# A change to a kernel

A Trainium2 kernel in Tile. Each change is traced through the code before it is run; then its result is given, and at the end why.

## The inputs

From the reference program:

~~~python
D_MODEL = 1024
BATCH = 1
SEQ = 2048
DEPTH = 1
DEC_BATCH = 8
DEC_SEQ = 1
PAST_LEN = 16384
PAGE_SIZE = 128
EPS = 1e-6
D_LRU = D_MODEL
LRU_BLOCKS = 8
LRU_BW = D_LRU // LRU_BLOCKS
LRU_C = 8.0
CONV_W = 4
GLA_HEADS = 4
GLA_DV = D_MODEL // GLA_HEADS
GLA_DK = GLA_DV // 2
GLA_RANK = 16
GLA_TAU = 16.0
GLA_CHUNK = 64
D_GLA = GLA_HEADS * GLA_DV
D_MIX = D_LRU + D_GLA
IN_SIZES = (D_LRU, D_LRU, GLA_HEADS * GLA_DK, GLA_HEADS * GLA_DK, D_GLA, GLA_RANK, D_GLA)
D_IN = sum(IN_SIZES)
SPLITS = [int(s) for s in np.cumsum(IN_SIZES)[:-1]]
kernel_name = "hymba_rglru_gla_adaln_step"
_drawn_inputs = setup_inputs
def setup_inputs(seed: int = 0) -> dict:
    key = jax.random.key(seed)
    ks = jax.random.split(key, 24)
    nrm = lambda k, s, sc: jax.random.normal(k, s, jnp.float32) * sc
    u = jax.random.uniform(ks[14], (DEPTH, D_LRU), jnp.float32, 0.9, 0.999)
    s = u ** (1.0 / LRU_C)
    lru_lambda = jnp.log(s) - jnp.log1p(-s)
    return {
        "x_prompt": nrm(ks[0], (BATCH, SEQ, D_MODEL), 1.0),
        "x_sample": nrm(ks[1], (DEC_BATCH, DEC_SEQ, D_MODEL), 1.0),
        "state_lru_h": nrm(ks[2], (DEPTH, DEC_BATCH, D_LRU), 0.5),
        "state_lru_conv": nrm(ks[3], (DEPTH, DEC_BATCH, CONV_W - 1, D_LRU), 1.0),
        "state_gla": nrm(ks[4], (DEPTH, DEC_BATCH, GLA_HEADS, GLA_DK, GLA_DV), 1.0),
        "c_prompt": nrm(ks[5], (BATCH, D_MODEL), 1.0),
        "c_sample": nrm(ks[6], (DEC_BATCH, D_MODEL), 1.0),
        "g_norm": 1.0 + nrm(ks[7], (DEPTH, D_MODEL), 0.02),
        "w_ada": nrm(ks[8], (DEPTH, D_MODEL, 3 * D_MODEL), 0.5 * D_MODEL ** -0.5),
        "b_ada": nrm(ks[9], (DEPTH, 3 * D_MODEL), 0.02),
        "w_in": nrm(ks[10], (DEPTH, D_MODEL, D_IN), D_MODEL ** -0.5),
        "conv_w": nrm(ks[11], (DEPTH, CONV_W, D_LRU), CONV_W ** -0.5),
        "conv_b": nrm(ks[12], (DEPTH, D_LRU), 0.02),
        "w_gate_x": nrm(ks[13], (DEPTH, LRU_BLOCKS, LRU_BW, LRU_BW), LRU_BW ** -0.5),
        "b_gate_x": nrm(ks[15], (DEPTH, D_LRU), 0.02),
        "w_gate_a": nrm(ks[16], (DEPTH, LRU_BLOCKS, LRU_BW, LRU_BW), LRU_BW ** -0.5),
        "b_gate_a": nrm(ks[17], (DEPTH, D_LRU), 0.02),
        "lru_lambda": lru_lambda,
        "w_gla_g2": nrm(ks[18], (DEPTH, GLA_RANK, GLA_HEADS * GLA_DK), GLA_RANK ** -0.5),
        "b_gla_g2": nrm(ks[19], (DEPTH, GLA_HEADS * GLA_DK), 0.02),
        "g_gla_norm": 1.0 + nrm(ks[20], (DEPTH, GLA_HEADS, GLA_DV), 0.02),
        "w_out": nrm(ks[21], (DEPTH, D_MIX, D_MODEL), D_MIX ** -0.5),
        "g_final": 1.0 + nrm(ks[22], (D_MODEL,), 0.02),
    }
def setup_inputs(seed=0):
    import zlib
    import numpy as np
    out = dict(_drawn_inputs(seed))
    spreads = {}
    factors = {'b_gate_x': 8.0, 'b_gate_a': 8.0, 'b_gla_g2': 5.926, 'g_gla_norm': 8.0, 'g_final': 2.796}
    for name, (base, spread) in spreads.items():
        noise = np.random.default_rng([zlib.crc32(name.encode()), seed]).standard_normal(out[name].shape)
        drawn = base * np.exp(spread * noise) if base else spread * noise
        out[name] = __import__('jax').numpy.asarray(drawn.astype(out[name].dtype))
    for name, factor in factors.items():
        out[name] = (out[name] * factor).astype(out[name].dtype)
    return out
~~~

## The kernel

This version passes the check below. Parts that the changes do not touch are left out, as marked.

~~~python
import heapq
from contextlib import ExitStack, contextmanager
import concourse.bass as bass
import concourse.tile as tile
from concourse import mybir
from concourse._compat import with_exitstack
F32 = mybir.dt.float32
F32R = mybir.dt.float32r
I32 = mybir.dt.int32
AF = mybir.ActivationFunctionType
OP = mybir.AluOpType
P = 128
D = 1024
KT = D // P
T = 2048
TH = T // 2
NS = 8
H = 4
DK = 128
DV = 256
RANK = 16
EPS = 1e-6
XA, ZA, Q0, K0, V0, GLR, ZG = 0, 1024, 2048, 2560, 3072, 4096, 4112
R_BADA, R_GN, R_CONV, R_H0, R_CW, R_CB, R_BX, R_BA, R_LAM, R_GG, R_BG2 = (
    0, 3, 4, 28, 36, 40, 41, 42, 43, 44, 45)
NROW = 46
KM = 16
PAD, PAD_XP = 16, 32
SEGS = (((0, 512), (512, 512)), ((0, 384), (384, 384), (768, 264)))
HEADS = (3, 0, 1, 2)
LRU_TILES = ((0,), (1, 2), (3, 4), (5, 6, 7))
CTS = (8, 0)
B11, T2, T1, B21, T3, B22, T4 = range(7)
A11, S2, S1, A12, S3, S4, A22 = range(7)
def dram(ap, off, pattern):
    return bass.AP(tensor=ap.tensor, offset=ap.offset + off, ap=pattern)
@with_exitstack
def hybrid_kernel(ctx, tc, i, o):
    nc = tc.nc
    V, S, G, PE, SP = nc.vector, nc.scalar, nc.gpsimd, nc.tensor, nc.sync
    const = ctx.enter_context(tc.tile_pool(name="const", bufs=1))
    dpool = ctx.enter_context(tc.tile_pool(name="dpool", bufs=1, space=bass.MemoryType.DRAM))
    psum = ctx.enter_context(tc.tile_pool(name="psum", bufs=1, space=bass.MemoryType.PSUM))
    def acc():
        return psum.tile([P, 512], F32, tag="acc", name="acc", bufs=4)
    def tps():
        return psum.tile([P, 512], F32, tag="tp", name="tp", bufs=2)
    mixd = dpool.tile([16, P, 16, P], F32, tag="mixd", name="mixd")
# ... lines 49 to 54 stand in the diff
    cp = p1.enter_context(tc.tile_pool(name="cp", bufs=1))
    hnp = p1.enter_context(tc.tile_pool(name="hnp", bufs=1))
    wp = p1.enter_context(tc.tile_pool(name="wp", bufs=2))
    xp = p1.enter_context(tc.tile_pool(name="xp", bufs=2))
    xp.tile([P, PAD_XP], F32, name="pad", bufs=1)
    jp = xp.tile([P, 512], I32, tag="f512", name="jp")[:, :P]
    G.iota(jp, pattern=[[1, P]], base=0, channel_multiplier=-1)
    V.tensor_scalar(ident, jp, 0.0, None, op0=OP.is_equal)
    stT = const.tile([P, KT, 20], F32, name="stT")
    mixs = const.tile([P, 16, NS], F32, name="mixs")
    sel4 = const.tile([P, NS], F32, name="sel4")
    sel2 = const.tile([P, 2, NS], F32, name="sel2")
    for n in range(2):
        V.tensor_tensor(sel2[:, n], ident[:, 32 * n:32 * n + NS], ident[:, 64 + 32 * n:64 + 32 * n + NS], op=OP.add)
    V.tensor_tensor(sel4, sel2[:, 0], sel2[:, 1], op=OP.add)
    mask = cp.tile([P, 1, P], F32, name="mask")
    V.tensor_scalar(mask[:, 0], jp, 0.0, None, op0=OP.is_ge)
    jc = cp.tile([P, 1], I32, name="jc")
    V.tensor_copy(jc, jp[:, 0:1])
    am = cp.tile([P, 4, P], F32, name="am")
    V.memset(am, 0.0)
    amh = cp.tile([P, 4, P], F32R, name="amh")
    aml = cp.tile([P, 4, P], F32R, name="aml")
    vecT = cp.tile([P, KT, NROW], F32, name="vecT")
    sc = cp.tile([P, KT, 32], F32, tag="sc", name="sc")
    V.memset(sc, 0.0)
    Gm = cp.tile([P, KT, 9], F32, name="Gm")
    Sh = cp.tile([P, KT, 9], F32, name="Sh")
    gsc = cp.tile([P, KT], F32, name="gsc")
    hbx = cp.tile([P, KT], F32, name="hbx")
    hba = cp.tile([P, KT], F32, name="hba")
    lc2 = cp.tile([P, KT], F32, name="lc2")
    lc4 = cp.tile([P, KT], F32, name="lc4")
    St = [cp.tile([P, DV], F32, name=f"S{h}") for h in range(H)]
    xac = cp.tile([P, KT, 3], F32, name="xac")
    hc = cp.tile([P, KT], F32, name="hc")
    g2s = cp.tile([P, H * DK], F32R, name="g2s")
    S.copy(g2s, am)
    last = {}
    @contextmanager
    def in_order(sp=False):
        traced = nc.cur_bb.bb.instructions
        before = {id(x) for x in traced}
        yield
        for x in list(traced):
            if id(x) in before or x.engine == SP.engine and not sp:
                continue
            if x.engine in last:
                tc.add_manual_dep(x, last[x.engine].name, mybir.DependencyInfo(
                    mybir.DependencyClass.NoSync, mybir.DependencyReason.DATA), reason="in_order")
            last[x.engine] = x
    def rsqrt(pool, out, ss, n, rows, scale):
        y = pool.tile([P, 16], F32, tag="rs_y", name="rs_y", bufs=1)[:rows, :n]
        t = pool.tile([P, 16], F32, tag="rs_t", name="rs_t", bufs=1)[:rows, :n]
        x = pool.tile([P, 16], F32, tag="rs_x", name="rs_x", bufs=1)[:rows, :n]
        V.tensor_scalar(x, ss, scale, EPS, op0=OP.mult, op1=OP.add)
        V.tensor_scalar(t.bitcast(I32), x.bitcast(I32), 1, None, op0=OP.logical_shift_right)
        V.tensor_scalar(y.bitcast(I32), t.bitcast(I32), -1, 0x5F3759DF, op0=OP.mult, op1=OP.add)
        for it in range(3):
            V.tensor_tensor(t, y, y, op=OP.mult)
            V.scalar_tensor_tensor(t, t, -0.5, x, op0=OP.mult, op1=OP.mult)
            V.scalar_tensor_tensor(out if it == 2 else y, t, 1.5, y, op0=OP.add, op1=OP.mult)
    gls = hnp.tile([P, TH + NS], F32R, name="gls")
    for c in (0, 512, TH + NS - 512):
        S.copy(gls[:, c:c + 512], am)
# ... lines 120 to 125 left out
    def squares(pool, xt, m=P, tag="f512", ss=None, j0=0):
        if ss is None:
# ... lines 128 to 140 left out
    def modulate(xt, g, kts):
        c = slice(g * 256, (g + 1) * 256)
        for k2 in range(kts[0], kts[1], 2):
# ... lines 144 to 152 left out
            V.tensor_tensor(hl[:, k2:k2 + 2, c], f, hh[:, k2:k2 + 2, c].bitcast(F32), op=OP.subtract)
# ... lines 154 to 159 left out
    def apply(pt, t0, k, m, low=True):
        c = slice(t0 * P, (t0 + m) * P)
# ... lines 162 to 169 left out
        def lower():
            V.tensor_tensor(l, f, h.bitcast(F32), op=OP.subtract)
        if low:
            lower()
        return lower
    def apply_first(pt, k, split):
        split(1)
# ... lines 177 to 181 left out
        for j, kt in enumerate(k):
            V.tensor_tensor(hl[:, kt, :256], f[:, j], hh[:, kt, :256].bitcast(F32), op=OP.subtract)
        split(1)
    def hn_load(g, now=True):
        xt = []
        for j in range(2):
# ... lines 188 to 196 left out
            xt.append(x)
# ... lines 198 to 207 left out
    def hn_sample():
        c = slice(TH, TH + NS)
        V.tensor_copy(hh[:, :, c], fs)
        V.tensor_tensor(hl[:, :, c], fs, hh[:, :, c].bitcast(F32), op=OP.subtract)
    parts = {}
    stores, splits, loads = [], [], []
    def weights(col, n, k0=0, nk=KT, samples=False, both=None, later=False, pieces=1):
        q = 48 if n == DV else 0
        c = slice(q, q + nk * n)
        if both is None:
# ... lines 218 to 221 left out
        if samples or not known:
            raw = wp.tile([P, 1088], F32, tag="wr", name="wr")[:, :nk * n].rearrange("p (k n) -> p k n", n=n)
            for k in range(0, nk, nk // pieces):
                r = slice(k, k + nk // pieces)
                load = lambda r=r: SP.dma_start(raw[:, r], i["w_in"][
                    0, (k0 + r.start) * P:(k0 + r.stop) * P, col:col + n].rearrange("(k p) n -> p k n", p=P))
                loads.append(load) if k else load()
        split = []
        for k in range(0, nk, nk // pieces):
            r = slice(k, k + nk // pieces)
            split += [lambda r=r: S.copy(hi[:, r], raw[:, r]),
                      lambda r=r: V.tensor_tensor(lo[:, r], raw[:, r], hi[:, r].bitcast(F32), op=OP.subtract)]
        if known:
            SP.dma_start(both[:, :, c].bitcast(F32), parts[col, k0])
        else:
            splits.extend(split)
            if not later:
                split_parts()
            parts[col, k0] = dpool.tile([P, 2, nk * n], F32, tag=f"w{col}_{k0}", name="parts")
            stores.append((parts[col, k0], both[:, :, c].bitcast(F32)))
            if not later:
# ... lines 243 to 273 left out
    def begin_values(tts, kts, first=False):
# ... lines 275 to 284 left out
        for tt in tts:
            value_mm(begun[tt][:, :DV + RANK], slice(tt * P, (tt + 1) * P), wv0, DV + RANK, kts)
    stx = ExitStack()
    st = stx.enter_context(tc.tile_pool(name="start", bufs=1))
# ... lines 289 to 301 left out
    def vectors(a, b, pv=None):
        pv = (tps() if pv is None else pv).rearrange("p (k r) -> p k r", r=64)
# ... lines 304 to 306 left out
    def constants():
# ... lines 308 to 313 left out
        S.activation(la, la, AF.Exp, scale=-1.0)
        S.activation(la, la, AF.Ln, bias=1.0)
        V.tensor_scalar(lb, vecT[:, :, R_LAM], 0.0, None, op0=OP.min)
        V.tensor_tensor(la, lb, la, op=OP.subtract)
        V.tensor_scalar(lc2, la, 4.0, None, op0=OP.mult)
        V.tensor_scalar(lc4, la, -2.0, None, op0=OP.mult)
    def rank_weights():
# ... lines 321 to 327 left out
        V.tensor_tensor(g2r, g2r, g2h.bitcast(F32), op=OP.subtract)
        V.tensor_scalar(g2r, g2r, ml[:48, 0:1], None, op0=OP.mult)
        V.scalar_tensor_tensor(g2s[:48], g2h.bitcast(F32), ml[:48, 1:2], g2r, op0=OP.mult, op1=OP.add)
    with tc.tile_pool(name="ada", bufs=1, side="right") as ap:
        wa = []
        def load_ada(c, kts=(0, 4)):
            for kt in kts:
                for n in range(2):
# ... lines 336 to 338 left out
                    wa.append(w)
# ... lines 340 to 348 left out
        wv0 = [weights(V0 + HEADS[0] * DV, DV + RANK, 0, 4, later=True, pieces=2)]
# ... lines 350 to 354 left out
        wkq0 = [weights(K0 + HEADS[0] * DK, DK, later=True)]
        load_ada(2)
        wv0.append(weights(V0 + HEADS[0] * DV, DV + RANK, 4, 4, later=True))
# ... lines 358 to 361 left out
        wkq0.append(weights(Q0 + HEADS[0] * DK, DK, both=st.tile([P, 2, D], F32R, name="wq"), later=True))
# ... lines 363 to 382 left out
        def ada_end(c, between=None):
# ... lines 384 to 390 left out
            k = slice(2 * c, 2 * c + 2)
# ... lines 392 to 435 left out
    def first_head():
# ... lines 437 to 439 left out
        def evict(tt, ps, low=None):
            hi, lo = vh[tt // 4][:, tt % 4], vl[tt // 4][:, tt % 4]
            S.copy(hi, ps[:, :DV])
            turn48 = low_rank(ps[:, DV:n], slice(0, P), tt * P, st)
            def lower():
                V.tensor_tensor(lo, ps[:, :DV], hi.bitcast(F32), op=OP.subtract)
            if low is None:
                lower()
            else:
                low.append(lower)
            return turn48
        def second(g, u, low=True):
            x = xt0[4 + 2 * g:6 + 2 * g]
            return apply(turn(x, (2 * u, 2 * u + 1)), 4 + 2 * g, (2 * u, 2 * u + 1), 2, low)
        def pair(a, kts):
            for kt in range(*kts):
                for tt in (a, a + 1):
                    if tt not in begun:
                        begun[tt] = acc()
                    value_mm(begun[tt][:, :n], slice(tt * P, (tt + 1) * P), wv0, n, (kt, kt + 1))
        with in_order():
# ... lines 461 to 466 left out
            low = []
            for tt in range(4):
                value_mm(begun[tt][:, :n], slice(tt * P, (tt + 1) * P), wv0, n, (6, KT))
                ranks.append(evict(tt, begun[tt], low))
            for f in low:
                f()
            project_part(pk0, wkq0[0], (6, KT))
            second(0, 0)
            second(0, 1)
# ... lines 476 to 481 left out
            def middle():
                second(0, 2)
                second(0, 3)
                d1.append(gla_decay(0, h, 0, True))
            pq = project(wkq0[1], 0, 512, middle)
            lower = [second(1, u, False) for u in range(2)]
# ... lines 488 to 492 left out
            second(1, 2)
            second(1, 3)
# ... lines 495 to 507 left out
    lp = hp = None
    hpx = ExitStack()
    def open_lp():
        nonlocal lp, hp
        stx.close()
        lp = p1.enter_context(tc.tile_pool(name="lp", bufs=1, reuse_waits="tile"))
        hp = hpx.enter_context(tc.tile_pool(name="hp", bufs=1, reuse_waits="tile"))
    def project(w, c0, n, mid=None):
        hi, lo, _ = w
        ps = acc()
        for kt in range(KT):
            a, b = hh[:, kt, c0:c0 + n], hl[:, kt, c0:c0 + n]
            PE.matmul(ps[:, :n], hi[:, kt], a, start=kt == 0, stop=False)
            PE.matmul(ps[:, :n], hi[:, kt], b, start=False, stop=False)
            PE.matmul(ps[:, :n], lo[:, kt], a, start=False, stop=kt == KT - 1)
            if mid and kt == 3:
                mid()
            if kt % 2:
                drip()
        return ps[:, :n]
    def spill(y, ct, half, c0, n):
        npr = min(n, TH - c0)
        t0 = (half * TH + c0) // P
        (G if half == 1 and ct in LRU_TILES[3][1:] else S).dma_start(
            mixd[t0:t0 + npr // P, :, ct].rearrange("t p c -> p t c"),
            y[:, :npr].rearrange("p (t c) -> p t c", c=P))
        if npr < n:
            V.tensor_copy(mixs[:, ct, :NS], y[:, npr:n])
    pend = []
    clock = [0, 0]
    def after(units, fn, gla=False):
        clock[1] += 1
        heapq.heappush(pend, (clock[0] + units, clock[1], fn, gla))
    def tick(units=1.0):
        clock[0] += units
        while pend and pend[0][0] <= clock[0]:
            heapq.heappop(pend)[2]()
    def flush():
        while pend:
            heapq.heappop(pend)[2]()
    def flush_gla():
        while any(e[3] for e in pend):
            e = min(e for e in pend if e[3])
            pend.remove(e)
            heapq.heapify(pend)
            e[2]()
    def ada_gate():
        pg = acc()
        def step(kt):
            ws = [xp.tile([P, TH + NS], F32, tag="xt", name="xt")[:, :D] for _ in range(2)]
            for n, w in enumerate(ws):
                SP.dma_start(w, i["w_ada"][0, (kt + n) * P:(kt + n + 1) * P, 2 * D:])
            def mm():
                for n in (1, 0):
                    for g in range(4):
                        PE.matmul(pg[32 * g:32 * g + 32, :256], sc[:, kt + n], ws[n][:, g * 256:(g + 1) * 256],
                                  start=kt == 0 and n == 1, stop=kt == KT - 2 and n == 0)
                if kt + 2 < KT:
                    step(kt + 2)
                else:
                    gr = xp.tile([P, 512], F32, tag="f512", name="gr")[:, :256]
                    S.copy(gr, pg[:, :256])
                    SP.dma_start(gated, gr)
                    after(4, out_weights)
            after(3, mm)
        step(0)
    second = []
    def out_weights():
        def begin(q):
            g = hp.tile([P, 2, 256], F32, tag="g", name="g")
            bt = hp.tile([P, 2, 256], F32, tag="t", name="bt")
            SP.dma_start(g, dram(gated, (8 + 32 * q) * 256, [[0, P], [64 * 256, 2], [1, 256]]))
            SP.dma_start(bt, dram(i["b_ada"], 2 * D + q * 256, [[0, P], [512, 2], [1, 256]]))
# ... lines 581 to 593 stand in the diff
            return r
        def one(ops, end):
            if not second and any(e[3] for e in pend):
# ... lines 597 to 623 stand in the diff
        g48 = (pool or gp).tile([P, 48], F32R, tag="g48", name="g48", bufs=4)
        V.tensor_copy(g48[r, :RANK], src)
        V.tensor_copy(g48[r, RANK:2 * RANK], src)
        V.tensor_tensor(g48[r, 2 * RANK:], src, g48[r, :RANK].bitcast(F32), op=OP.subtract)
        q = t0 // P % 4
        def turn48():
            if q == 0:
                pt48[0] = tps()
            PE.transpose(pt48[0][:48, q * P:q * P + m], g48[r].bitcast(F32), ident[r, r])
            if q == 3 or t0 == TH:
                V.tensor_copy(gls[:48, t0 - q * P:t0 + m], pt48[0][:48, :q * P + m])
        return turn48
    pt48 = [None]
    def sample_values(h, w, n):
        n4 = n // 4
        vs = gp.tile([P, DV], F32, tag="os", name="vs")
        ps = acc()
        for kt in range(KT):
            raw = w[kt // 4][2]
            for g in range(4):
                PE.matmul(ps[32 * g:32 * g + NS, :n4], fs[:, kt], raw[:, kt % 4, g * n4:(g + 1) * n4],
                          start=kt == 0, stop=kt == KT - 1)
        for g in range(4):
            r = slice(32 * g, 32 * g + NS)
            (S.copy if g % 2 else V.tensor_copy)(vs[r, :min(n4, DV - g * n4)], ps[r, :min(n4, DV - g * n4)])
        for g in range(4):
            c = slice(g * n4, min((g + 1) * n4, DV))
            SP.dma_start(vsd[h][:, c], vs[32 * g:32 * g + NS, :c.stop - c.start])
        if n > DV:
            r = slice(96, 96 + NS)
            return low_rank(ps[r, DV - 3 * n4:n4], r, TH)
        return lambda: None
    def new_values():
        return [[gp.tile([P, 4, DV], F32R, tag=tag, name=tag, bufs=2) for _ in range(2)] for tag in ("vh", "vl")]
    def values(half, h, w):
        first = h == HEADS[0]
        n = DV + (RANK if first else 0)
        vh, vl = new_values()
        turns = [sample_values(h, w, n)] if half == 1 else []
        for tt in range(8):
            if tt == 4:
                while drips:
                    drip()
            c = slice(tt * P, (tt + 1) * P)
            ps = acc()
            value_mm(ps[:, :n], c, w, n, (0, KT))
            hi, lo = vh[tt // 4][:, tt % 4], vl[tt // 4][:, tt % 4]
            S.copy(hi, ps[:, :DV])
            V.tensor_tensor(lo, ps[:, :DV], hi.bitcast(F32), op=OP.subtract)
            if len(turns) == 3 or tt == 7 and turns:
                turns.pop(0)()
            if first:
                turns.append(low_rank(ps[:, DV:n], slice(0, P), tt * P))
            tick(0.5)
        for f in turns:
            after(1, f, True)
        return vh, vl
    def decay(h, c0, n):
        ps = acc()
        PE.matmul(ps[:, :n], g2s[:, h * DK:(h + 1) * DK], gls[:, c0:c0 + n], start=True, stop=True)
        ps = ps[:, :n]
        b2 = vecT[:, h, R_BG2:R_BG2 + 1]
        xb = gp.tile([P, 512], F32, tag="xb", name="xb", bufs=3)[:, :n]
        e = gp.tile([P, 512], F32, tag="e", name="e", bufs=2)[:, :n]
        S.activation(e, ps, AF.Abs, bias=b2)
        V.tensor_scalar(xb, ps, b2, 0.0, op0=OP.add, op1=OP.min)
        S.activation(e, e, AF.Exp, scale=-1.0)
        S.activation(e, e, AF.Ln, bias=1.0)
        V.tensor_tensor(xb, xb, e, op=OP.subtract)
        return xb
    def gla_decay(half, h, s, begin=None, b=None):
# ... lines 695 to 697 left out
        if b is None:
# ... lines 699 to 710 left out
        V.tensor_tensor(f[:, 1:1 + nch], b3[:, :, 127], b3[:, :, 63], op=OP.subtract)
# ... lines 712 to 716 left out
        V.tensor_tensor(b3, b3, mid[:, :nch, None].to_broadcast([P, nch, P]), op=OP.subtract)
# ... lines 718 to 721 left out
    def gla_qk(half, h, s, wq, wk, dec, pk=None, pq=None):
# ... lines 723 to 725 left out
        if pk is None:
            pk = project(wk, c0, n)
        V.tensor_tensor(e2[:, :npr], pk[:, :npr], e2[:, :npr], op=OP.mult)
        if smp is not None:
            V.tensor_copy(smp[:, 1], pk[:, npr:n])
        tick()
        if pq is None:
            pq = project(wq, c0, n)
        V.scalar_tensor_tensor(e1[:, :npr], pq[:, :npr], DK ** -0.5, e1[:, :npr], op0=OP.mult, op1=OP.mult)
        if smp is not None:
            V.tensor_scalar(smp[:, 0], pq[:, npr:n], DK ** -0.5, None, op0=OP.mult)
        return e1, e2, f, smp
    def gla_start(half, h, s, prep):
# ... lines 739 to 744 left out
        for c in range(nch):
            t = slice(c * P, (c + 1) * P)
            PE.matmul(pa[:, t], ki[:, t], qi[:, t], start=True, stop=True)
        for c in range(nch):
            t = slice(c * P, (c + 1) * P)
# ... lines 750 to 752 left out
        S.copy(amh[:, :nch], am[:, :nch])
        V.tensor_tensor(aml[:, :nch], am[:, :nch], amh[:, :nch].bitcast(F32), op=OP.subtract)
        kT = [xp.tile([P, 512], F32R, tag="f512", name="kTh"), gp.tile([P, 512], F32R, tag="kTl", name="kTl")]
        S.copy(kT[0][:, :nch * P], pk[:, :nch * P])
        V.tensor_tensor(kT[1][:, :nch * P], pk[:, :nch * P], kT[0][:, :nch * P].bitcast(F32), op=OP.subtract)
# ... lines 758 to 762 left out
    def gla_chunk(half, h, s, c, prep, run, v):
# ... lines 764 to 766 left out
        t = slice(c * P, (c + 1) * P)
# ... lines 768 to 791 left out
    def sample_state(h, smp, b0, st, done):
# ... lines 793 to 806 left out
        after(3, lambda: sample_out(h, b0, st, s0, done), True)
# ... lines 808 to 816 left out
        V.tensor_tensor(os_, os_, po, op=OP.add)
# ... lines 818 to 826 left out
        S.activation(z, ps, AF.Tanh, scale=0.5)
        V.scalar_tensor_tensor(z, z, 1.0, ps, op0=OP.add, op1=OP.mult)
        return z
    def gla_out(half, h, s, on, os_, zs):
        c0, n = SEGS[half][s]
        nch = min(n, TH - c0) // P
        for dt in range(2):
# ... lines 834 to 836 left out
            if os_ is not None:
# ... lines 838 to 842 left out
    def gla_head(half, h, wv=None):
# ... lines 844 to 852 left out
        def chunks(s, c):
            nch = min(SEGS[half][s][1], TH - SEGS[half][s][0]) // P
            if c == 0:
                prep[s, "run"] = gla_start(half, h, s, prep[s])
                after(1.5 if half else 1, lambda: chunks(s, 1), True)
                return
            gla_chunk(half, h, s, c - 1, prep[s], prep[s, "run"], v)
            if c < nch:
                after(1, lambda: chunks(s, c + 1), True)
                return
            gla_norm(nch, prep[s, "run"])
            after(2.5 if half else 1 if s + 1 < ns else 2, lambda: finish(s), True)
            if s + 1 < ns:
                after(0, lambda: chunks(s + 1, 0), True)
            elif half == 1:
                SP.dma_start(o[4][0, 0, h], St[h])
        def finish(s):
            if (s, 1) not in zs or (s == 2 and os_[0] is None):
                after(1, lambda: finish(s), True)
                return
            gla_out(half, h, s, prep[s, "run"][1], os_[0] if s == 2 else None, [zs[s, 0], zs[s, 1]])
        def sample(smp, b0):
            sample_state(h, smp, b0, state, lambda: os_.__setitem__(0, state[1]))
# ... lines 876 to 880 left out
        for s in range(ns):
# ... lines 882 to 890 left out
            if s == 0:
                after(2 if h == HEADS[0] else 1, lambda: chunks(0, 0), True)
            tick()
        if half == 1:
            after(1, lambda: sample(prep[2][3], 0), True)
            after(3, lambda: sample(prep[2][3], 4), True)
# ... lines 897 to 907 left out
    def lru_units(half, last_a=None):
        n = TH + half * NS
        n_ = slice(0, n)
        pr = slice(0, TH)
        sm = slice(TH, TH + NS)
        def t_(tag, dt=F32, extra=0):
            return lp.tile([P, TH + NS + extra], dt, tag=tag, name=tag)
        def conv(j, s, xa, cv, xh, xl):
            c0, sn = SEGS[half][s]
            c = slice(c0, c0 + sn)
            cq = slice(c0, min(c0 + sn, TH))
# ... lines 919 to 935 left out
            S.copy(xh[:, c], cv[:, c])
            V.tensor_tensor(xl[:, c], cv[:, c], xh[:, c].bitcast(F32), op=OP.subtract)
        def gates(t, ss):
# ... lines 939 to 942 left out
            for s in ss:
                c0, sn = SEGS[half][s]
                c = slice(c0, c0 + sn)
# ... lines 946 to 970 left out
            res.append(h)
        def out(j, s, h, z):
            if not h:
                after(1, lambda: out(j, s, h, z))
                return
            c0, sn = SEGS[half][s]
            V.scalar_tensor_tensor(z, h[0][:, c0:c0 + sn], 0.5, z, op0=OP.mult, op1=OP.mult)
            spill(z, j, half, c0, sn)
        class Tile:
            pass
        def xa_load(j):
            t = Tile()
            t.j, t.res = j, []
            t.wx = weights(XA + j * P, P)
            wg = lp.tile([P, 2, 2, P], F32R, tag="wg", name="wg", bufs=2)
            t.wgh, t.wgl = wg[:, 0], wg[:, 1]
            if j in parts:
                SP.dma_start(wg.bitcast(F32), parts[j])
                return t
            raw = lp.tile([P, 2, P], F32, tag="wgr", name="wgr")
            SP.dma_start(raw[:, 0], i["w_gate_x"][0, j])
            SP.dma_start(raw[:, 1], i["w_gate_a"][0, j])
            S.copy(t.wgh, raw)
            V.tensor_tensor(t.wgl, raw, t.wgh.bitcast(F32), op=OP.subtract)
            parts[j] = dpool.tile([P, 2, 2, P], F32, tag=f"wg{j}", name="parts")
            SP.dma_start(parts[j], wg.bitcast(F32))
            return t
        def xa_unit(t, s):
            j = t.j
            if s == 0:
                t.xh, t.xl, t.xa, t.cv = t_("xh", F32R, 56), t_("xl", F32R), t_("xa", extra=8), t_("cv")
                if half == 0:
                    V.memset(t.xa[:, :3], 0.0)
                else:
                    V.tensor_copy(t.xa[:, :3], xac[:, j])
            c0, sn = SEGS[half][s]
            ps = project(t.wx, c0, sn)
            S.copy(t.xa[:, 3 + c0:3 + c0 + sn], ps)
            conv(j, s, t.xa, t.cv, t.xh, t.xl)
            tick()
            if last_a is None:
                after(3 if j == LRU_TILES[3][-1] or half == 1 else 2, lambda: gates(t, [s]))
            elif s == len(SEGS[half]) - 1:
                after(3 if j == LRU_TILES[3][-1] else 2, lambda: gates(t, range(s + 1)))
        def za_load(t):
            t.wz = weights(ZA + t.j * P, P)
        def za_unit(t, s):
            c0, sn = SEGS[half][s]
            z = silu2(t.wz, c0, sn)
            after(2, lambda: out(t.j, s, t.res, z))
            tick()
        return xa_load, xa_unit, za_load, za_unit
    def lru(half, js):
        xa_load, xa_unit, za_load, za_unit = lru_units(half)
        ss = range(len(SEGS[half]))
        for j in js:
            t = xa_load(j)
            for s in ss:
                xa_unit(t, s)
            za_load(t)
            for s in ss:
                za_unit(t, s)
    def lru_last_a(js):
        xa_load, xa_unit, za_load, za_unit = lru_units(0)
        xt = [hn_load(0)]
        lru(0, js[:-1])
        t = xa_load(js[-1])
        za_load(t)
        flush_gla()
        xt += [hn_load(1), hn_load(2)]
        for s in range(2):
            xa_unit(t, s)
            za_unit(t, s)
            for g in range(2 * s, 2 * s + 2):
                for k in range(0, KT, 2):
                    drips.append(lambda g=g, k=k: modulate(xt[g], g, (k, k + 2)))
                if g == 0:
                    drips.append(lambda: xt.append(hn_load(3, False)))
                if g == 1:
                    drips.append(lambda: normalize(xp, xt[3]))
        drips.append(hn_sample)
    for k, h in enumerate(HEADS):
        gla_head(0, h, wv0 if k == 0 else None)
        if k == 0:
            ada_gate()
        if k < 3:
            lru(0, LRU_TILES[k])
        else:
            lru_last_a(LRU_TILES[k])
    second.append(1)
    for k, h in enumerate(HEADS):
        gla_head(1, h)
        lru(1, LRU_TILES[k][:1] if k == 3 else LRU_TILES[k])
    flush_gla()
    gpx.close()
    hpx.close()
    mp = ctx.enter_context(tc.tile_pool(name="mp", bufs=1, side="right", reuse_waits="tile"))
    def low(t):
        return t[:, 1].bitcast(F32)
    def hi_part(t, k=slice(0, 4), src=None):
        S.copy(t[:, 0, k], (low(t) if src is None else src)[:, k])
    def lo_part(t, k=slice(0, 4), src=None):
        V.tensor_tensor(t[:, 1, k], (low(t) if src is None else src)[:, k], t[:, 0, k].bitcast(F32), op=OP.subtract)
    wts = {}
    wplace = {}
# ... lines 1076 to 1087 stand in the diff
        return n, (mp if n < 4 else wo).tile([P, 2, 4, P], F32R, tag=f"a{n}", name="a")
    seq = [(0, p) for p in range(8)] + [(1, p) for p in (6, 7, 5, 4, 3, 2, 1, 0)]
    class Pair:
        def __init__(self, n):
            self.n = n
            self.f, self.p = seq[n]
            self.a = [None] * 7
            self.s = {}
        def rows(self, t, q):
            k = CTS[self.f] + 4 * q
            return mixd[2 * self.p + t, :, k:k + 4]
        def new(self, *ops):
            for q in ops:
                self.a[q] = new_a()
        def lo(self, q):
            return low(self.a[q][1])
        def hi(self, q):
            if q in self.s:
                self.new(q)
            hi_part(self.a[q][1], src=self.s.get(q))
        def lower(self, q):
            lo_part(self.a[q][1], src=self.s.get(q))
        def split(self, q):
            self.hi(q)
            self.lower(q)
        def stage(self, q, n):
            self.s[q] = wo.tile([P, 4, P], F32, tag=f"s{n}", name="s")
            return self.s[q]
        def load(self):
            self.a21 = wo.tile([P, 4, P], F32, tag="a21", name="a21")
            self.new(A22, A11, A12)
            SP.dma_start(self.a21, self.rows(1, 0))
            SP.dma_start(self.lo(A22), self.rows(1, 1))
            SP.dma_start(self.lo(A11), self.rows(0, 0))
            SP.dma_start(self.lo(A12), self.rows(0, 1))
        def combos(self, i):
            if i == 0:
                V.tensor_tensor(self.stage(S1, 0), self.a21, self.lo(A22), op=OP.add)
                self.hi(A11)
                V.tensor_tensor(self.stage(S2, 1), self.s[S1], self.lo(A11), op=OP.subtract)
            elif i == 1:
                V.tensor_tensor(self.stage(S3, 2), self.lo(A11), self.a21, op=OP.subtract)
            elif i == 2:
                self.hi(S2)
                self.lower(A11)
            elif i == 3:
                self.lower(S2)
                s = self.s[S4] = self.s[S2]
                V.tensor_tensor(s, self.lo(A12), s, op=OP.subtract)
                self.hi(S1)
            elif i == 4:
                self.split(A12)
                self.hi(S3)
            elif i == 5:
                self.lower(S1)
                self.lower(S3)
                self.hi(S4)
            else:
                self.lower(S4)
                self.split(A22)
        def new_z(self):
            n = self.n
# ... lines 1150 to 1170 left out
        def product(self, q, c=slice(0, 512), done=True):
            if q == 0:
                self.x, self.y, self.zz = acc(), tps(), acc()
            if self.n == 15 and q == T4:
# ... lines 1175 to 1182 left out
            for k in range(4):
                for u, v in ((0, 0), (0, 1), (1, 0)):
                    PE.matmul(ps, t[:, u, k], w[:, v, k, c], start=(q < 3 or ps is own) and (k, u, v) == (0, 0, 0),
                              stop=(k, u) == (3, 1), skip_group_check=True)
            if done:
                free.append(self.a[q][0])
        def sums(self, q, c=slice(0, 512)):
# ... lines 1190 to 1194 left out
            if q == 0:
                self.p1 = wo.tile([P, 1, 512], F32, tag=f"p1{self.n % 2}", name="p1")
                S.copy(self.p1[:, 0], self.x)
                return
            if self.n < 2 and q == 3:
                S.copy(z[:, n], ps)
# ... lines 1201 to 1210 left out
        def square(self, t, c=slice(0, D), n=None):
# ... lines 1212 to 1214 left out
            n = t if n is None else n
# ... lines 1216 to 1218 left out
        def end(self, t):
            V.scalar_tensor_tensor(self.z[t], self.z[t], self.r[:, t:t + 1], gfin, op0=OP.mult, op1=OP.mult)
        def store(self, t):
# ... lines 1222 to 1224 left out
    def inverse_root(sm, ss, m, n, b=None):
        v, y, t = [sm[:m, 4 + 4 * k:4 + 4 * k + n] for k in range(3)]
        if b is None:
# ... lines 1228 to 1233 left out
        V.tensor_tensor(t, y, y, op=OP.mult)
        V.scalar_tensor_tensor(t, t, -0.5, v, op0=OP.mult, op1=OP.mult)
        V.scalar_tensor_tensor(y, t, 1.5, y, op0=OP.add, op1=OP.mult)
        return y
    def last_rows(x, before):
        c = (slice(0, 256), slice(256, 512), slice(512, D))
# ... lines 1240 to 1242 left out
        pairs[14].store(1)
# ... lines 1244 to 1254 left out
        V.scalar_tensor_tensor(z[0], z[0], y, gfin, op0=OP.mult, op1=OP.mult)
        x.store(0)
# ... lines 1257 to 1266 left out
        for q, h in ((S, c[2]), (SP, slice(0, 512))):
# ... lines 1268 to 1277 left out
    for x in pairs[:2]:
# ... lines 1279 to 1282 left out
        def first(x=x, r=r):
            V.tensor_tensor(r[:, 0], r[:, 0], r[:, 1], op=OP.add)
            V.tensor_tensor(r[:, 0], r[:, 0], x.lo(A11), op=OP.subtract)
            x.s[S2] = r[:, 0]
            x.split(A11)
        early += [first, lambda x=x: x.split(S2)]
# ... lines 1289 to 1291 left out
    for k, f in enumerate(early):
        after(2 + 0.75 * k, f)
# ... lines 1294 to 1296 left out
    for j in LRU_TILES[3][1:]:
        ts.append(xa_load(j))
# ... lines 1299 to 1306 left out
    wo = ctx.enter_context(tc.tile_pool(name="wo", bufs=1, reuse_waits="tile"))
    def places(tag, n, bufs=1, dt=F32):
# ... lines 1309 to 1311 left out
    def gap(n):
        gaps.append(wo.tile([P, n], F32, name=f"gap{len(gaps)}"))
# ... lines 1314 to 1349 left out
    def sample_rows(q):
        for n in range(2):
            sraws.append(raw(n))
# ... lines 1353 to 1359 left out
    def sample_end(step):
        if step == 0:
# ... lines 1362 to 1364 left out
        elif step == 1:
# ... lines 1366 to 1368 left out
        elif step == 2:
            for g in range(4):
                r = slice(32 * g, 32 * g + NS)
                S.copy(smp["ev"][r], pss[r])
        elif step < 5:
            n = step - 3
            c = slice(n * 512, (n + 1) * 512)
# ... lines 1376 to 1378 left out
        elif step == 5:
# ... lines 1380 to 1390 left out
    def state_outputs(n):
# ... lines 1392 to 1397 left out
        S.copy(sr[:20, n * 512:(n + 1) * 512], pt[:20])
# ... lines 1399 to 1408 left out
    def first_loads():
        for x in (x0, x1):
            x.a21 = wo.tile([P, 4, P], F32, tag="a21", name="a21") if x is x0 else part(0)
# ... lines 1412 to 1428 left out
        x = wo.tile([P, 2, 2, D], F32, tag="w7", name="x")
        for n, y in enumerate((x0, x1)):
            y.x0 = [x[:, n, 0], x[:, n, 1]]
            y.load_x(y.x0)
    def first_two(f, q=None):
        for x in (x0, x1):
            f(x) if q is None else f(x, q)
    def first_s3(x):
        V.tensor_tensor(x.s[S3], x.s[S3], x.a21, op=OP.subtract)
    def first_s4(x):
        V.tensor_tensor(x.stage(S4, x.n), x.lo(A12), x.lo(A22), op=OP.subtract)
    def first_s4_end(x):
        V.tensor_tensor(x.s[S4], x.s[S4], x.s[S3], op=OP.add)
    def later(f, *a):
        return lambda: f(*a)
    hi, lower = Pair.hi, Pair.lower
    at(0, 0, later(load_w, 0, T3, 4), later(first_two, hi, S1), later(first_two, lower, S1), later(first_two, first_s3),
       later(first_two, hi, S3), later(first_two, lower, S3))
    at(0, 1, later(first_two, first_s4), later(first_two, hi, A12), later(first_two, lower, A12), later(split_w, 0, B21),
       later(load_w, 0, B22, 5))
    at(0, 2, later(split_w, 0, T3), later(first_two, first_s4_end), later(load_w, 0, T4, 6))
    at(0, 3, later(first_two, hi, S4), later(split_w, 0, B22), later(first_two, lower, S4), pairs[2].load)
    at(0, 4, later(split_w, 0, T4), later(x0.split, A22), later(pairs[2].combos, 0), later(x1.split, A22))
    at(0, 5, *[later(pairs[2].combos, k) for k in (1, 2, 3)], later(pairs[2].load_z, 0), later(pairs[2].load_z, 1), first_x)
    at(0, 6, *[later(pairs[2].combos, k) for k in (4, 5, 6)], pairs[3].load)
    at(1, 3, x0.add_x, x0.store_z)
    at(1, 5, x1.add_x)
    at(1, 6, x1.store_z)
    for n in range(2, 16):
        g = n - 1
        x, prev = pairs[n], pairs[n - 1]
        if prev.f:
            at(g, 0, later(prev.square, 0))
            at(g, 1, later(prev.square, 1), prev.root)
            at(g, 2, later(prev.end, 0))
            at(g, 3, later(prev.end, 1), later(prev.store, 0))
            at(g, 4, later(prev.store, 1))
        elif 2 < n < 8:
            at(g, 2, prev.store_z)
        if n + 1 < 16:
            for k in range(7):
                at(g, k, later(pairs[n + 1].combos, k))
            at(g, 6 if n == 2 else 5, later(pairs[n + 1].load_z, 0))
            at(g, 6, later(pairs[n + 1].load_z, 1))
        if n + 2 < 16:
            at(g, 3, pairs[n + 2].load)
    for q in range(8):
        g, k = 2 + q // 2, q % 2
        if q == 0:
            at(g, 3, later(sample_rows, 0))
        elif k:
            at(g, 6, later(sample_mm, q - 1), later(sample_rows, q))
        else:
            at(g, 3, later(sample_mm, q - 1), later(sample_rows, q))
    at(6, 3, later(sample_mm, 7), later(sample_end, 0))
    for k, (g, j) in enumerate(((8, 0), (8, 5), (9, 0), (9, 5), (9, 6), (10, 5))):
        at(g, j, later(sample_end, k + 1))
    at(11, 5, later(state_outputs, 0))
    at(12, 5, later(state_outputs, 1))
    at(6, 0, later(SP.dma_start, gfin, dram(i["g_final"], 0, [[0, P], [1, D]])))
    at(2, 5, later(load_w, 1, B11, 7))
    for k, q in enumerate((T2, T1, B21, T3, B22, T4)):
# ... lines 1491 to 1498 stand in the diff
        first_loads()
        for g, group in enumerate([pairs[:2]] + [[x] for x in pairs[2:]]):
            for k in range(7):
                for x in group:
                    if x.n == 15 and k > 3:
                        break
                    x.product(k)
                    if before:
                        before()
                    before = later(x.sums, k)
                for f in work.get((g, k), ()):
                    if group[0].n < 15 or k < 4:
                        f()
        last_rows(pairs[15], before)
_INS = ["x_prompt", "x_sample", "state_lru_h", "state_lru_conv", "state_gla", "c_prompt", "c_sample",
        "g_norm", "w_ada", "b_ada", "w_in", "conv_w", "conv_b", "w_gate_x", "b_gate_x", "w_gate_a",
        "b_gate_a", "lru_lambda", "w_gla_g2", "b_gla_g2", "g_gla_norm", "w_out", "g_final"]
_OUTS = [(1, 2048, 1024), (8, 1, 1024), (1, 1, 1024), (1, 1, 3, 1024), (1, 1, 4, 128, 256),
         (1, 8, 1024), (1, 8, 3, 1024), (1, 8, 4, 128, 256)]
def build(shapes):
    import concourse.bacc as bacc
    nc = bacc.Bacc("TRN2", target_bir_lowering=False, num_devices=1, dynamic_dma_scratch_size=2048)
    ins = {n: nc.dram_tensor(f"in_{n}_dram", shapes[n], F32, kind="ExternalInput").ap() for n in _INS}
    outs = [nc.dram_tensor(f"out_{k}_dram", s, F32, kind="ExternalOutput").ap() for k, s in enumerate(_OUTS)]
    with tile.TileContext(nc) as tc:
        hybrid_kernel(tc, ins, outs)
    return nc
def kernel(**inputs):
    import numpy as np
    from concourse.bass_utils import run_bass_kernel_spmd
    arrays = {f"in_{n}_dram": np.ascontiguousarray(inputs[n]) for n in _INS}
    nc = build({n: inputs[n].shape for n in _INS})
    r = run_bass_kernel_spmd(nc, [arrays], core_ids=[0])
    return tuple(r.results[0][f"out_{k}_dram"] for k in range(len(_OUTS)))
~~~

## The check

Each version is built for the chip and then run in the instruction-level simulator with its race detector on. The run must end, and the outputs must be finite and agree with the reference within bounds. A version can fail by a data race, a semaphore race, a deadlock, NaN or inf, wrong values, a read of memory that it has not written, or a refusal by the build. The simulator fills memory that was never written with NaN and refuses most reads of bytes that still belong to an earlier tile. Tile gives a tile its slot at its first write; tiles of one tag take their slots in the order in which the code first writes them, while other ready work may be reordered; a deadlock over slots is found when the kernel is built.

## Change 1, to the kernel above

~~~diff
--- before.py
+++ after.py
@@ -49,6 +49,7 @@
     gated = dpool.tile([P, 256], F32, tag="gated", name="gated")
     vsd = dpool.tile([H, NS, DV], F32, tag="vsd", name="vsd")
     wd = dpool.tile([2, 7, P, 4, 512], F32, tag="wd", name="wd")
+    wd2 = dpool.tile([2, P, 2, 4, 512], F32R, tag="wd2", name="wd2")
     zd = dpool.tile([16, P, D], F32, tag="zd", name="zd")
     ident = const.tile([P, P], F32, name="ident")
     p1 = ExitStack()
@@ -581,13 +582,13 @@
             r = load(8 * q)
             def add():
                 V.tensor_tensor(g, g, bt, op=OP.add)
-                after(1, lambda: step(8 * q, r, g))
+                after(0.5, lambda: step(8 * q, r, g))
             after(4, add)
         def where(s):
             return s // 8, s // 4 % 2, s % 4
         def load(s):
             q, f, m = where(s)
-            r = hp.tile([P, 2, 2, 256], F32, tag="r", name="r", bufs=2)
+            r = hp.tile([P, 2, 2, 256], F32, tag="r", name="r")
             for a in range(2):
                 k = CTS[f] + 4 * a + m
                 SP.dma_start(r[:, a], i["w_out"][0, k * P:(k + 1) * P].rearrange("p (b n) -> p b n", b=2)[:, :, q * 256:q * 256 + 256])
@@ -597,27 +598,36 @@
                 after(0.5, lambda: one(ops, end))
                 return
             with tc.issue_after(next(x for x in reversed(list(nc.cur_bb.bb.instructions)) if x.engine == V.engine)):
-                V.tensor_tensor(*ops[0][:3], op=ops[0][3])
-            if ops[1:]:
-                after(0.5, lambda: one(ops[1:], end))
-            else:
-                after(1, end)
+                ops[0]()
+            after(0.5, (lambda: one(ops[1:], end)) if ops[1:] else end)
         def step(s, r, g):
-            later = load(s + 1) if s % 8 < 7 else None
             t = hp.tile([P, 3, 256], F32, tag="t", name="t")
             b11, b12, b21, b22 = r[:, 0, 0], r[:, 0, 1], r[:, 1, 0], r[:, 1, 1]
+            q, f, m = where(s)
+            c = slice(q * 256, q * 256 + 256)
+            def op(*a):
+                return lambda: V.tensor_tensor(*a[:3], op=a[3])
+            def split(n, x):
+                p = hp.tile([P, 2, 256], F32R, tag="p", name="p", bufs=2)
+                S.copy(p[:, 0], x)
+                V.tensor_tensor(p[:, 1], x, p[:, 0].bitcast(F32), op=OP.subtract)
+                for h in range(2):
+                    SP.dma_start(wd2[n, :, h, m, c], p[:, h])
             def store():
-                q, f, m = where(s)
                 for x, ops in ((r[:, 0], (B11, T1)), (r[:, 1], (B21, B22)), (t, (T2, T3, T4))):
                     for n, k in enumerate(ops):
-                        SP.dma_start(wd[f, k, :, m, q * 256:q * 256 + 256], x[:, n])
-                if later is not None:
-                    after(1, lambda: step(s + 1, later, g))
+                        if not (f and k in (B22, T4)):
+                            SP.dma_start(wd[f, k, :, m, c], x[:, n])
+                if s % 8 < 7:
+                    after(1, lambda: again(s + 1, g))
                 elif q == 0:
                     after(1, lambda: begin(1))
-            one([(r[:, 0], r[:, 0], g, OP.mult), (r[:, 1], r[:, 1], g, OP.mult), (t[:, 1], b22, b12, OP.subtract),
-                 (b12, b12, b11, OP.subtract), (t[:, 0], b22, b12, OP.subtract), (t[:, 2], b21, t[:, 0], OP.subtract)],
-                store)
+            one([op(r[:, 0], r[:, 0], g, OP.mult), op(r[:, 1], r[:, 1], g, OP.mult), op(t[:, 1], b22, b12, OP.subtract),
+                 op(b12, b12, b11, OP.subtract), op(t[:, 0], b22, b12, OP.subtract), op(t[:, 2], b21, t[:, 0], OP.subtract)]
+                + ([lambda: split(0, b22), lambda: split(1, t[:, 2])] if f else []), store)
+        def again(s, g):
+            r = load(s)
+            after(1.5, lambda: step(s, r, g))
         begin(0)
     def low_rank(src, r, t0, pool=None):
         m = r.stop - r.start
@@ -1076,12 +1086,16 @@
     def load_w(f, q, place):
         pool = mp if place < 2 else wo
         w = wts[f, q] = pool.tile([P, 2, 4, 512], F32R, tag=f"w{place}", name="w")
-        SP.dma_start(low(w), wd[f, q])
+        if f and q in SPLIT:
+            SP.dma_start(w, wd2[SPLIT.index(q)])
+        else:
+            SP.dma_start(low(w), wd[f, q])
     def split_w(f, q, ks=range(4)):
         for k in ks:
             k = slice(k, k + 1)
             hi_part(wts[f, q], k)
             lo_part(wts[f, q], k)
+    SPLIT = (B22, T4)
     free = []
     def new_a():
         n = free.pop(0)
@@ -1491,8 +1505,7 @@
         at(6, k + 1, later(load_w, 1, q, k))
     for g, k, q, ks in ((3, 4, B11, (0, 1)), (3, 5, B11, (2, 3)), (6, 3, T2, (0, 1)), (6, 4, T2, (2, 3)),
                         (6, 5, T1, (0, 1)), (6, 6, T1, (2, 3)), (7, 0, B21, (0, 1)), (7, 1, B21, (2, 3)),
-                        (7, 1, T3, (0,)), (7, 2, T3, (1, 2, 3)), (7, 3, B22, (0, 1, 2)), (7, 4, B22, (3,)),
-                        (7, 4, T4, (0, 1)), (7, 5, T4, (2, 3))):
+                        (7, 1, T3, (0,)), (7, 2, T3, (1, 2)), (7, 3, T3, (3,))):
         at(g, k, later(split_w, 1, q, ks))
     before = None
     with in_order(True):
~~~

### Trace

1. The diff, in order.
   - A DRAM tile `wd2` [2, P, 2, 4, 512] of dtype F32R is added.
   - `add` schedules `step` after 0.5 instead of 1.
   - Tag `r` in `hp` drops from 2 buffers to 1.
   - `one` now calls closures and schedules the next, or `end`, at 0.5.
   - `step` loses its prefetch. It gains `op` and `split`, with a new tag `p` ([P, 2, 256] F32R, bufs=2) and DMAs into `wd2`. Stores of B22 and T4 to `wd` are skipped when f is 1.
   - `again` loads `r` and then steps 1.5 later.
   - `load_w` reads `wd2` for (1, B22) and (1, T4).
   - `SPLIT` is added. The `split_w` schedule loses B22 and T4 and moves T3.

2. Is the shape of `wd2` right? The write is `SP.dma_start(wd2[n, :, h, m, c], p[:, h])`. With n, h and m fixed and c 256 wide, the destination is [128, 256] and the source `p[:, h]` is [128, 256]. The read takes `wd2[SPLIT.index(q)]`, shaped [128, 2, 4, 512], into `w` of [P, 2, 4, 512]. Index 0 is B22 and index 1 is T4. `split(0, b22)` and `split(1, t[:, 2])` agree with that, since the store list gives r[:, 1] n=1 as B22 and t n=2 as T4. Shapes and indices close.

3. Are all bytes of `wd2` written? f is 1 for s = 4..7 (m = 0..3, q = 0, columns 0..255) and for s = 12..15 (q = 1, columns 256..511). Both halves h are written each time. That covers 4 × 512 columns for each n and h, so coverage is complete. `wd[1, B22]` and `wd[1, T4]` are no longer written, and `load_w(1, ...)` no longer reads them. The f = 0 tiles still use `wd`.

4. Space in `hp`: `r` was 2 × 2·2·256·4 = 8192 bytes per partition and is now 4096. `p` adds 2 × 2·256·4 = 4096. The total is unchanged.

5. Can one `r` slot deadlock or clobber? `again(s+1)` is pushed by `store` after its DMAs have been written in the code. For s = 0, the loads of `r` for s = 1 therefore follow all readers of the earlier `r`: the vector ops, and the SP stores of `r[:, 0]` and `r[:, 1]`. For s = 4, the reader `S.copy(p[:, 0], x)` with x = b22 also comes earlier. At s = 7, `begin(1)` loads the next `r` only after `store`. No reader of the old tile is written after the new tile's first write, so there is no slot cycle. `g` and `t` follow the same order.

6. Does `p` with two slots hold? Each f = 1 step makes two `p` tiles. Each is written by `S.copy`, then by the vector subtract, and is read by two SP DMAs. A third tile waits on the first tile's DMAs, which precede it in the code. This closes.

7. Are the values of `split` right? b22 has been multiplied by g and is not rewritten later (`b12` and `t[:, 0]` only read it). `t[:, 2]` is computed by op 6, before op 8. The high part is the F32R-rounded copy and the low part is x − high, the same arithmetic as `hi_part` and `lo_part`. With `bitcast(F32)` on the read, the Vector operands are ordinary.

8. `issue_after` now wraps `ops[0]()`, which for `split` includes a ScalarE copy and SP DMAs. The edge is added from instructions on the vector instruction's engine only, so the copy and the DMAs get none. The subtract gets an edge to an earlier instruction. This makes no cycle.

9. Does the pace let all 16 steps finish before `hpx.close()`? A plain step was six ops at 0.5 spacing (2.5), then 1, then 1, which is 4.5 units. It is now 3 + 1 + 1.5 = 5.5, and 6.5 for f = 1. Sixteen steps come to about 96 units against 72. Tick sites in omitted lines keep the available total from being formed, so this stays open and is not counted as a finding.

10. T3 is split in (7,2) for ks 1, 2 and in (7,3) for k 3. T3 is q = 4, so its product in group 8 comes after. For B22 and T4, `load_w` at (6, 6) and (6, 7) or similar fills both halves by DMA. Is (6, 7) ever run? The loop is `enumerate((T2, T1, B21, T3, B22, T4))` with `at(6, k + 1, ...)`, so k + 1 runs 1..6. B22 lands at (6, 5) and T4 at (6, 6), both inside `range(7)`.

11. Are the new DMA operands legal for their queue? The source in `SP.dma_start(wd2[n, :, h, m, c], p[:, h])` is an F32R tile, and the destination is an F32R DRAM tile without a bitcast. In `SP.dma_start(w, wd2[SPLIT.index(q)])` both are F32R as well. "DMA: Bandwidth & Descriptors" in the Trainium skill states that a DMA reads a float32r source as float32, so a float32r destination always counts as a cast. It also states that a cast during DMA is possible only from GpSimd, and that this is enforced at build time. Both new DMAs are issued from SP, which is HWDGE.

12. Does equality of the two dtypes rescue it? By that statement it does not, since the source is taken as float32 while the destination remains float32r. The printed code around it takes the other form: `SP.dma_start(both[:, :, c].bitcast(F32), parts[col, k0])`, `SP.dma_start(wg.bitcast(F32), parts[j])`, `SP.dma_start(parts[j], wg.bitcast(F32))` with `parts` in F32, and `low(t)`, which returns `t[:, 1].bitcast(F32)`. No printed line of the earlier version starts a DMA with an F32R destination. The new lines have no bitcast on either side.

13. Is the first such line certainly traced? `step(4, ...)` has f = 1 and appends the `split` closures. The first reaches `SP.dma_start(wd2[0, :, 0, 0, 0:256], p[:, 0])` while the kernel is being traced. Even if that one were somehow skipped, `load_w(1, B22, ...)` at (6, 5) is unconditional. The build meets the cast on every schedule.

14. Weighing: shapes, coverage, slots and arithmetic hold on the printed lines, and the longer pacing is only an open count. The float32r destinations on the SP queue are certain and are met while the kernel is built. The forecast is that the build refuses the kernel over a casting DMA issued from a hardware-DGE engine.

Verdict before the run: the build refuses it (chance of passing: 6 in 100).

### Result

The version was refused by the build.

~~~text
ValueError: only gpsimd can initiate dmas that cast (dtypes that differ, or float32r to float32r), but attempted to cast in_=AP(tensor=Tile(name='p_6225', shape=VecI64([128, 2, 256]), dtype=dt.float32r, base_partition=0, manual_sbuf_range=None, manual_base_name=None, donated_from=None), offset=0, ap=[[512, 128], [1, 256]], const_val=None, runtime_checks=(), dep_tracking_offset=None) to out=AP(tensor=Tile(name='wd2_67', shape=VecI64([2, 128, 2, 4, 512]), dtype=dt.float32r, base_partition=0, manual_sbuf_range=None, manual_base_name=None, donated_from=None), offset=0, ap=[[4096, 128], [1, 256]], const_val=None, runtime_checks=(), dep_tracking_offset=None)
  line 602, in <lambda>: after(0.5, (lambda: one(ops[1:], end)) if ops[1:] else end)
  line 601, in one: ops[0]()
  line 627, in <lambda>: + ([lambda: split(0, b22), lambda: split(1, t[:, 2])] if f else []), store)
  line 615, in split: SP.dma_start(wd2[n, :, h, m, c], p[:, h])
~~~

## Trying a fix

Steps 11 and 12 found this fault. The message's `p_6225` is `p[:, h]` and `wd2_67` is `wd2`, both float32r, at line 615 in `split`. The load `SP.dma_start(w, wd2[SPLIT.index(q)])` has the same slip, so both ends need float32 operands.

~~~diff
--- before.py
+++ after.py
@@ -50,5 +50,5 @@
     vsd = dpool.tile([H, NS, DV], F32, tag="vsd", name="vsd")
     wd = dpool.tile([2, 7, P, 4, 512], F32, tag="wd", name="wd")
-    wd2 = dpool.tile([2, P, 2, 4, 512], F32R, tag="wd2", name="wd2")
+    wd2 = dpool.tile([2, P, 2, 4, 512], F32, tag="wd2", name="wd2")
     zd = dpool.tile([16, P, D], F32, tag="zd", name="zd")
     ident = const.tile([P, P], F32, name="ident")
@@ -613,5 +613,5 @@
                 V.tensor_tensor(p[:, 1], x, p[:, 0].bitcast(F32), op=OP.subtract)
                 for h in range(2):
-                    SP.dma_start(wd2[n, :, h, m, c], p[:, h])
+                    SP.dma_start(wd2[n, :, h, m, c], p[:, h].bitcast(F32))
             def store():
                 for x, ops in ((r[:, 0], (B11, T1)), (r[:, 1], (B21, B22)), (t, (T2, T3, T4))):
@@ -1088,5 +1088,5 @@
         w = wts[f, q] = pool.tile([P, 2, 4, 512], F32R, tag=f"w{place}", name="w")
         if f and q in SPLIT:
-            SP.dma_start(w, wd2[SPLIT.index(q)])
+            SP.dma_start(w.bitcast(F32), wd2[SPLIT.index(q)])
         else:
             SP.dma_start(low(w), wd[f, q])
~~~

Both DMAs now move float32 to float32, as the printed `parts` transfers do, so no cast remains on SP. The bytes are kept, including the rounded high parts, and no tile changes size. A second fault may have been hidden: the slower steps of the output weights may not finish before `hpx.close()`, which rests on left-out lines. That count is the main risk; a pass is more likely than not. Chance of passing: 79 in 100.

The patched version was refused by the build.

~~~text
AssertionError: assertion failed: !self.released
  line 545, in tick: heapq.heappop(pend)[2]()
  line 622, in <lambda>: after(1, lambda: again(s + 1, g))
  line 629, in again: r = load(s)
  line 591, in load: r = hp.tile([P, 2, 2, 256], F32, tag="r", name="r")
~~~

### A second try, on top of the first

The first fault is gone: `split` no longer stops the build, and the fault that it hid, left open by step 9, now shows. `again` at line 629 calls `load`, whose `hp.tile` at line 591 meets a released pool, so `hpx.close()` had run before the sixteen steps ended. A step took 2.5 + 1 + 1 = 4.5 units; change 1 makes it 2.5 + 0.5 + 1 + 1.5 = 5.5, or 6.5 with the two `split` closures: 96 against 72 in all, and ticks of a whole unit round half units up. A repair must trace every step while `hp` is open. Shorter delays would rest on left-out ticks; recording the last `store` in `second` and ticking until then does not.

~~~diff
--- before.py
+++ after.py
@@ -623,4 +623,6 @@
                 elif q == 0:
                     after(1, lambda: begin(1))
+                else:
+                    second.append(1)
             one([op(r[:, 0], r[:, 0], g, OP.mult), op(r[:, 1], r[:, 1], g, OP.mult), op(t[:, 1], b22, b12, OP.subtract),
                  op(b12, b12, b11, OP.subtract), op(t[:, 0], b22, b12, OP.subtract), op(t[:, 2], b21, t[:, 0], OP.subtract)]
@@ -1073,4 +1075,6 @@
         lru(1, LRU_TILES[k][:1] if k == 3 else LRU_TILES[k])
     flush_gla()
+    while len(second) < 2:
+        tick()
     gpx.close()
     hpx.close()
~~~

The line between the two loops over `HEADS` puts one entry in `second`, the last `store` another, so the `while` loop ends only after s = 15. With `second` filled, `one` no longer waits for GLA work, so the chain always advances and `tick` keeps the heap's order. No tile is added. The remaining `lru` entries now run earlier relative to left-out code, and later weight loads may hide another fault; both look smaller than the certainty that `hp` stays open. Chance of passing: 77 in 100.

The patched version passed the check.

The pass confirms that the F32 `wd2`, the two `bitcast` views and the drain before `hpx.close()` suffice together; the patched version was not run on a chip. The patch cures both faults. It gives up part of the spread: steps still open, and other due entries of `pend`, are now traced in one block there. How many remain rests on left-out ticks. The delays in `one` and `again` are another place to mend, untried.

## Why change 1 failed

The rule that decides the first fault is in the Trainium skill's page "DMA: Bandwidth & Descriptors": a float32r source is read as float32, so a float32r destination always casts, and only SWDGE may cast. Before the change, the printed DMAs into float32r tiles went through a float32 view, as in `both[:, :, c].bitcast(F32)` and `low(w)`. The view moves the same bytes, and `p` already holds its rounded parts.

The second fault follows another rule: a deferred closure that takes a tile from a pool has to be called before that pool is released. Only the pace of the ticks kept that order in the earlier version, since `flush_gla()` takes out only the entries marked as GLA work, and the steps of `out_weights` are not marked so.

On a chip. The build refuses this version, so no program exists and nothing reaches a chip.

The trace in hindsight. Steps 11 to 13 decided the first fault: they name the rule, the missing bitcasts and the first traced line, all confirmed by the message.

Step 9 asked the right question about the second fault. It left the count open because of left-out tick sites, and the first try's run answered it: the steps did not all finish before `hpx.close()`. The doubt that step 14 set aside as "only an open count" was real.

Step 10 is false in two places. "its product in group 8 comes after": group 0 holds two pairs, so pair 8, the first with f = 1, is group 7. T3 is multiplied at (7, 4), right after the split at (7, 3), and the order still holds. "at (6, 6) and (6, 7) or similar": the loads are at (6, 5) and (6, 6), as that step itself ends by finding.

Step 7 misnames a reader of `b22`. The op that writes `b12` reads `b12` and `b11`; the ops that read `b22` after its product with `g` and before the split write `t[:, 1]` and `t[:, 0]`. Its conclusion, that `b22` is not rewritten, holds.

To carry over. When a change adds a DMA on SP or ACT that touches a float32r tile, check that the destination is not float32r: equal float32r dtypes on both sides still count as a cast, and F32 operands on both sides avoid it. When a change lengthens a chain of deferred steps, check that every step that takes a tile is still called before its pool is closed; a drain before the close secures that whatever the pace.
